# A change to a kernel

A Trainium2 kernel in raw Bass. Each change is traced through the code before it is run; then its result is given, and at the end why.

## The inputs

From the reference program:

~~~python
D_MODEL = 1024
BATCH = 1
SEQ = 256
DEPTH = 1
DEC_BATCH = 8
DEC_SEQ = 8
PAST_LEN = 2048
PAGE_SIZE = 128
MIX_WIDTH = D_MODEL
RET_WIDTH = MIX_WIDTH // 2
RET_HEADS = 4
RET_HEAD_DIM = RET_WIDTH // RET_HEADS
MLSTM_WIDTH = MIX_WIDTH - RET_WIDTH
MLSTM_HEADS = 4
MLSTM_HEAD_DIM = MLSTM_WIDTH // MLSTM_HEADS
CONV_WIDTH = 4
CHUNK = 128
ROPE_BASE = 10000.0
N_EXPERTS = 32
TOP_K = 4
D_FF = D_MODEL
SWIGLU_LIMIT = 7.0
SWIGLU_ALPHA = 1.702
EXPERT_BLOCK = 128
N_MOD = 6
EPS = 1e-6
PROJ_SIZES = (RET_WIDTH, RET_WIDTH, RET_WIDTH, RET_WIDTH, 2 * MLSTM_WIDTH, MLSTM_WIDTH, MLSTM_WIDTH, MLSTM_HEADS, MLSTM_HEADS)
PROJ_COLS = sum(PROJ_SIZES)
kernel_name = 'hybrid_retention_mlstm_moe_step'
_drawn_inputs = setup_inputs
def setup_inputs(seed: int = 0) -> dict:
    key = jax.random.key(seed)
    ks = iter(jax.random.split(key, 32))
    f32 = jnp.float32
    def nrm(shape, scale):
        return jax.random.normal(next(ks), shape, f32) * scale
    return {
        'x_prompt': nrm((BATCH, SEQ, D_MODEL), 1.0),
        'x_sample': nrm((DEC_BATCH, DEC_SEQ, D_MODEL), 1.0),
        'c_prompt': nrm((BATCH, D_MODEL), 1.0),
        'c_sample': nrm((DEC_BATCH, D_MODEL), 1.0),
        'state_ret': nrm((DEPTH, DEC_BATCH, RET_HEADS, RET_HEAD_DIM, RET_HEAD_DIM), 0.5),
        'state_mlstm_c': nrm((DEPTH, DEC_BATCH, MLSTM_HEADS, MLSTM_HEAD_DIM, MLSTM_HEAD_DIM), 0.5),
        'state_mlstm_n': nrm((DEPTH, DEC_BATCH, MLSTM_HEADS, MLSTM_HEAD_DIM), 0.5),
        'state_mlstm_m': nrm((DEPTH, DEC_BATCH, MLSTM_HEADS), 1.0),
        'state_conv': nrm((DEPTH, DEC_BATCH, CONV_WIDTH - 1, 2 * MLSTM_WIDTH), 1.0),
        'w_mod': nrm((DEPTH, D_MODEL, N_MOD * D_MODEL), 0.5 * D_MODEL ** -0.5),
        'b_mod': nrm((DEPTH, N_MOD * D_MODEL), 0.02),
        'g_mix': 1.0 + nrm((DEPTH, D_MODEL), 0.02),
        'g_ffn': 1.0 + nrm((DEPTH, D_MODEL), 0.02),
        'w_in': nrm((DEPTH, D_MODEL, PROJ_COLS), D_MODEL ** -0.5),
        'b_igate': nrm((DEPTH, MLSTM_HEADS), 0.1),
        'b_fgate': jnp.linspace(3.0, 6.0, MLSTM_HEADS, dtype=f32)[None, :] + nrm((DEPTH, MLSTM_HEADS), 0.1),
        'w_conv': nrm((DEPTH, CONV_WIDTH, 2 * MLSTM_WIDTH), CONV_WIDTH ** -0.5),
        'b_conv': nrm((DEPTH, 2 * MLSTM_WIDTH), 0.02),
        'g_ret': 1.0 + nrm((DEPTH, RET_HEADS, RET_HEAD_DIM), 0.02),
        'g_mlstm': 1.0 + nrm((DEPTH, MLSTM_HEADS, MLSTM_HEAD_DIM), 0.02),
        'w_out': nrm((DEPTH, MIX_WIDTH, D_MODEL), MIX_WIDTH ** -0.5),
        'w_router': nrm((DEPTH, D_MODEL, N_EXPERTS), D_MODEL ** -0.5),
        'b_router': nrm((DEPTH, N_EXPERTS), 0.01),
        'w_up': nrm((DEPTH, N_EXPERTS, D_MODEL, 2 * D_FF), D_MODEL ** -0.5),
        'b_up': nrm((DEPTH, N_EXPERTS, 2 * D_FF), 0.02),
        'w_down': nrm((DEPTH, N_EXPERTS, D_FF, D_MODEL), D_FF ** -0.5),
        'b_down': nrm((DEPTH, N_EXPERTS, D_MODEL), 0.02),
        'g_final': 1.0 + nrm((D_MODEL,), 0.02),
    }
def setup_inputs(seed=0):
    import zlib
    import numpy as np
    out = dict(_drawn_inputs(seed))
    spreads = {}
    factors = {'g_ffn': 3.414,
     'g_ret': 7.69,
     'g_mlstm': 8.0,
     'b_router': 5.831,
     'b_up': 8.0,
     'b_down': 33.583,
     'g_final': 9.349}
    for name, (base, spread) in spreads.items():
        noise = np.random.default_rng([zlib.crc32(name.encode()), seed]).standard_normal(out[name].shape)
        drawn = base * np.exp(spread * noise) if base else spread * noise
        out[name] = __import__('jax').numpy.asarray(drawn.astype(out[name].dtype))
    for name, factor in factors.items():
        out[name] = (out[name] * factor).astype(out[name].dtype)
    return out
~~~

## The kernel

This version passes the check below. Parts that the changes do not touch are left out, as marked.

~~~python
import numpy as np
import concourse.bass as bass
from concourse import mybir
from contextlib import ExitStack
D = 1024
KD = D // 128
SEQ, NSEQ, TS = 256, 8, 8
NTOK = SEQ + NSEQ * TS
NT = 3
ROWS = [128, 128, 64]
H = 4
HD = 128
NE = 32
# ... lines 14 to 17 left out
BIG_BLOCK = 128
SIZES = (32, 64, 128)
ROUNDS = -(-NTOK // BIG_BLOCK)
# ... lines 21 to 63 left out
def build(nc, a):
# ... lines 65 to 70 left out
    with ctx:
        WORDS = 53100
        mem = ctx.enter_context(nc.sbuf_tensor("mem", [128, WORDS], F32))
        psum = ctx.enter_context(nc.psum_tensor("psum", [128, 8, 512], F32))
        def at(off, *shape):
            n = int(np.prod(shape))
            assert off + n <= WORDS, (off, shape)
            v = mem[:, off:off + n]
            if len(shape) == 1:
                return v
            names = "abcd"[:len(shape)]
            return v.rearrange(f"p ({' '.join(names)}) -> p {' '.join(names)}",
                               **{k: s for k, s in zip(names, shape)})
# ... lines 84 to 100 left out
        C0 = cursor[0]
        for k, v in tabs.items():
            const_off[k] = take(v.shape[1])
        CW = cursor[0] - C0
# ... lines 105 to 107 left out
        ident = K("ident")
# ... lines 109 to 111 left out
        coefA = at(take(KD * 9), KD, 9)
        coefF = at(take(KD * 9), KD, 9)
# ... lines 114 to 122 left out
        wr = at(take(KD * NE), KD, NE)
        pos = at(take(NT * 33), NT, 33)
        gate = at(take(NT * 33), NT, 33)
        route = at(take(NT * NE), NT, NE)
        brout = at(take(NE), NE)
# ... lines 128 to 144 left out
        hT = at(o, KD, NTOK)
# ... lines 146 to 148 left out
        Pg = at(o + 1024, NT, 128); G = at(o + 1408, NTOK); P = at_bf(o + 1728, NT, 128)
        bsel = at_bf(o + 1920, 128)
        o += KD * NTOK
        modr = at(o, 12, 128)
        bparts = at_bf(o, 3 * D)
        o += 1536
        modT = at(o, 48, 9); o += 432
        o2 = o
        rk = at(o, NT, 512); rv = at(o + 1536, NT, 512); yfin = at(o, NT, D); prow = at(o + 1536, D)
        acc = yfin; o += 3072
        o3 = o
        mo = at(o, NT, 512); rg = at(o + 1536, NT, 512); xin = at(o, NT, D); gateA = xin
        h2p = at_bf(o, 3, NT, D); o += 3072
        o4 = o
        rq = at(o, NT, 512); crow = at(o, D); o += 1536
        gateF = at(o, NT, D)
        gnorm = at(o, 2, 512)
# ... lines 166 to 168 left out
        qkT = at(o, KD, NTOK); o += KD * NTOK
        rT = at(o, KD, NTOK); xnT = rT; o += KD * NTOK
        x2 = at(o5 + 296, NT, D)
        sel = at(o5 + 3368, 4, NTOK)
        xnT2 = at(o5 + 4648, KD, NTOK); lgT = at(o5 + 4648, NTOK)
        gt_ = at(o5 + 3368, 2, 512); sg = at(o5 + 4392, 2, 512); li = at(o5 + 5416, 2, 512)
        actT = at(o5 + 6440, KD, 128); yd = at(o5 + 7464, 2, 512)
# ... lines 176 to 184 left out
        vmask0 = at(o, NSEQ, HD); convrow = at(o, D); lgTm = at(o, NTOK); o += 1024
# ... lines 186 to 193 left out
        brows = at(4 * SLOT, 3 * D)
        def vmask(i):
            return vmask0 if i % 2 == 0 else at(2 * SLOT + 6 * NSEQ * (HD + 1), NSEQ, HD)
# ... lines 197 to 202 stand in the diff
        def tmpA_v(n):
            return tmpA.rearrange("p h j -> p (h j)")[0:n, 0:H * n]
        sems = {}
        def S(name):
            if name not in sems:
                sems[name] = ctx.enter_context(nc.semaphore(name))
            return sems[name]
# ... lines 210 to 222 left out
        def flat(bank0, n):
            return psum[:, bank0:bank0 + -(-n // 512), :].rearrange("p b n -> p (b n)")[:, 0:n]
        def chained(eng, name):
            n = [0]
            def step(ins):
                n[0] += 1
                ins.then_inc(S(name), 1)
                eng.wait_ge(S(name), n[0])
            return step
        COL = {"rq": 0, "rk": 512, "rv": 1024, "rg": 1536, "mqk0": 2048, "mqk1": 2560, "mv": 3072, "mo": 3584}
        CH = (["mod0", "mod1", "mod2", "mod3", "mqk0", "mod4", "mqk1", "mod5", "rq", "mod6", "rk", "mod7",
               "mv", "mod8", "rv", "mod9", "mo", "mod10", "rg", "mod11", "out0", "out1"])
        NCH = len(CH)
# ... lines 236 to 246 left out
        OUTS += [f"xnT{k}" for k in range(KD)]
# ... lines 248 to 264 left out
        GROUPS = [(0, 0), (1, 0), (0, 1), (1, 1), (0, 2), (1, 2)]
        def tok(t):
            return slice(128 * t, 128 * t + ROWS[t])
        block = ctx.enter_context(nc.Block())
        @block.sync
# ... lines 270 to 281 stand in the diff
            def load_state(i):
                src = a["state_mlstm_c"] if i >= H else a["state_ret"]
                sp.dma_start(S0(i)[:, :, 0:HD], src[0][:, i % H].rearrange("b d e -> d b e"))\
                    .then_inc(S(f"S0_in{i}"), 16)
            for c in (2, 3):
                sp.wait_ge(used[c], USES[c])
            for i in range(2, 2 * H):
                load_state(i)
            sp.wait_ge(S("mod_biased"), 12)
            load_state(0)
            load_state(1)
            def expert_chunk(e, c):
                if c < 4:
                    src = a["w_up"][0][e, 256 * c:256 * (c + 1), :].rearrange("(j p) n -> p j n", p=128)
                    dst = at(c * SLOT, 2, 2 * D)
                else:
                    src = a["w_down"][0][e, 512 * (c - 4):512 * (c - 3), :].rearrange("(j p) n -> p j n", p=128)
                    dst = at(c * SLOT, 4, D)
                sp.dma_start(dst, src).then_inc(loaded[c], 16)
            sp.wait_ge(S("S0_out"), 16 * 2 * H)
            for c in (2, 3, 5, 0, 1, 4):
                if c < 4:
                    sp.wait_ge(used[c], USES[c])
                elif c == 5:
                    sp.wait_ge(S("y_ready"), len(GROUPS))
                    sp.wait_ge(S("state_out"), 16 * STORES)
                else:
                    sp.wait_ge(S("bias_split"), 1)
                expert_chunk(0, c)
            with sp.Fori(1, NE) as e:
                for c in range(6):
                    sp.wait_ge(used[c], e + USES[c])
                    expert_chunk(e, c)
            sp.wait_ge(S("counts_ready"), 1)
            most = sp.value_load(counts_i[0:1, NE:NE + 1], min_val=0, max_val=NTOK)
            with sp.If(most > BIG_BLOCK):
                with sp.Fori(1, ROUNDS) as r:
                    with sp.Fori(0, NE) as e:
                        for c in range(6):
                            sp.wait_ge(used[c], r * NE + e + USES[c])
                            expert_chunk(e, c)
            with sp.Else():
                sp.nop()
            sp.wait_ge(S("y_out"), 16 * 2)
# ... lines 326 to 332 stand in the diff
            def take_chunk(n):
                pe.wait_ge(loaded[n % 4], 16 * (n // 4 + 1))
                return slot8(n % 4)
            pe.wait_ge(S("tables_in"), 16)
            pe.wait_ge(S("c_silu"), 1)
            for k in range(KD):
                last = pe.transpose(psum[:, 0, 32 * k:32 * k + 9], crow[0:9, 128 * k:128 * k + 128], ident[0:9, 0:9])
            last.then_inc(S("projected"), 1)
            pe.wait_ge(S("params_in"), 16 * 5)
            for k in range(KD):
                last = pe.transpose(psum[:, 1, 31 * k:31 * k + 31], prow[0:31, 128 * k:128 * k + 128], ident[0:31, 0:31])
            last.then_inc(S("projected"), 1)
            pe.wait_ge(S("nstate_in"), 16)
            pe.transpose(psum[:, 2, 0:32], nrow[0:32, :], ident[0:32, 0:32]).then_inc(S("projected"), 1)
# ... lines 347 to 355 left out
                pe.wait_ge(used[n % 4], n // 4 + 1)
                pe.nop().then_inc(S("projected"), 1)
# ... lines 358 to 366 stand in the diff
                    n = ROWS[t]
                    tri = K("tri") if t < 2 else K("triS")
# ... lines 369 to 377 left out
            SPREADS = {("rv", 0): (0, 0), ("rv", 1): (0, 1), ("mo", 0): (1, 0), ("mo", 1): (1, 1),
                       ("rg", 0): (2, 0), ("rg", 1): (2, 1)}
# ... lines 380 to 385 left out
            for k in range(KD):
                q = Q[f"xnT{k}"]
                bank_free(q)
                for t in range(NT):
                    last = pe.transpose(psum[:, q % BANKS, tok(t)], xin[0:ROWS[t], t, 128 * k:128 * k + 128],
                                        ident[0:ROWS[t], 0:ROWS[t]])
                last.then_inc(S("projected"), 1)
            pe.wait_ge(S("h_ready"), 1)
            for n in range(4, 20):
# ... lines 395 to 465 left out
                if name == "rv":
                    for h in range(2 * H):
                        src = (rq, rk)[h // H]
# ... lines 469 to 482 left out
            def scores(g):
                kind, t = GROUPS[g]
                n = ROWS[t]
                src = qkT if kind else rT
# ... lines 487 to 493 left out
            for g, (kind, t) in enumerate(GROUPS):
                n = ROWS[t]
                w = HD + kind
                src = qkT if kind else rT
# ... lines 498 to 502 left out
                if g:
                    pe.wait_ge(S("combined"), g)
# ... lines 505 to 545 left out
                            last = pe.matmul(psum[:, 0, NSEQ * h:NSEQ * h + NSEQ], km[0:64, 2, 128 * h:128 * h + 128],
                                             K("seqmask")[0:64, :], start=True, stop=True)
                        last.then_inc(S("stateS_done"), 1)
# ... lines 549 to 578 stand in the diff
                    w = take_chunk(20 + u)
                    if i >= 2:
                        pe.wait_ge(S("residual"), i - 1)
                    for k in range(KD):
                        if t < 2:
                            last = pe.matmul(psum[:, 6 + u, :], hT[:, k, tok(t)], w[:, k, :],
                                             start=(k == 0), stop=(k == KD - 1))
                            continue
                        for v in range(2):
                            last = pe.matmul(psum[64 * v:64 * v + 64, 6 + u, 0:256], hT[:, k, tok(t)],
# ... lines 589 to 593 left out
            gate_rows(KD + 6, 10)
            pe.wait_ge(S("xn2_ready"), 3)
            i = KD + 12
            for k in range(KD):
                pe.wait_ge(S("evac2"), i - 5)
                for t in range(NT):
                    last = pe.transpose(psum[:, i % 6, tok(t)], yfin[0:ROWS[t], t, 128 * k:128 * k + 128],
                                        ident[0:ROWS[t], 0:ROWS[t]])
                last.then_inc(S("proj2"), 1)
                i += 1
            pe.wait_ge(S("h2_ready"), 1)
            for k in range(KD):
                last = pe.matmul(psum[0:32, 6, 0:NTOK], wr[:, k, :], hT[:, k, :], start=(k == 0), stop=(k == KD - 1))
            last.then_inc(S("routerT"), 1)
            for t in range(NT):
                pe.wait_ge(S("evac2"), KD * 2 + 12)
# ... lines 610 to 689 left out
            def scatter(it, t):
# ... lines 691 to 697 left out
                last.then_inc(S("scattered"), 1)
            def expert(r, e, it, count, count_next):
# ... lines 700 to 705 left out
                pe.wait_ge(S("added"), 3 * it + 1)
# ... lines 707 to 711 left out
                pe.wait_ge(S("added"), 3 * it + 2)
                for t in range(NT):
                    n = ROWS[t]
                    last = pe.transpose(psum[:, 7, tok(t)], Pg[0:n, t, :], ident[0:n, 0:n])
                last.then_inc(S("Pg_turned"), 1)
                scatter(it, 2)
                pe.wait_ge(S("added"), 3 * it + 3)
                by_size(pe, count, lambda slots: down(it, slots))
            def last_scatter(its):
                pe.wait_ge(S("G_ready"), its + 1)
                pe.wait_ge(S("y_copied"), its + 1)
                pe.wait_ge(S("added"), 3 * its + 1)
                for t in range(NT):
                    if t == 2:
                        pe.wait_ge(S("added"), 3 * its + 2)
                    scatter(its, t)
# ... lines 728 to 730 left out
            with pe.Fori(0, NE) as e:
                count = pe.value_load(counts_i[0:1, bass.ds(e, 1)], min_val=0, max_val=NTOK)
                count_next = pe.value_load(counts_i[0:1, bass.ds(e + 1, 1)], min_val=0, max_val=NTOK)
                expert(0, e, e, count, count_next)
            most = pe.value_load(counts_i[0:1, NE:NE + 1], min_val=0, max_val=NTOK)
            with pe.If(most > BIG_BLOCK):
                with pe.Fori(1, ROUNDS) as r:
                    gather(r * (NE + 1), None)
                    with pe.Fori(0, NE) as e:
                        expert(r, e, r * NE + e, None, None)
                last_scatter(NE * ROUNDS)
            with pe.Else():
                last_scatter(NE)
        @block.scalar
        def _(act):
            for dst, src in ((prow[0:4, :], a["w_conv"][0]), (prow[4:5, :], a["b_conv"]),
                             (prow[5:6, :], a["g_mix"]), (prow[6:7, :], a["g_ffn"]),
# ... lines 748 to 753 stand in the diff
            act.dma_start(wg[:, :, :], a["w_in"][0][:, 4096:4104].rearrange("(k p) n -> p k n", p=128)).then_inc(S("small_in"), 16)
            act.dma_start(igf[:, 0:4], a["b_igate"][0].partition_broadcast(128)).then_inc(S("small_in"), 16)
            act.dma_start(igf[:, 4:8], a["b_fgate"][0].partition_broadcast(128)).then_inc(S("small_in"), 16)
            act.dma_start(wr[:, :, :], a["w_router"][0].rearrange("(k p) n -> p k n", p=128)).then_inc(S("small_in"), 16)
            act.dma_start(brout, a["b_router"][0].partition_broadcast(128)).then_inc(S("small_in"), 16)
# ... lines 759 to 766 stand in the diff
                act.wait_ge(S("projected"), Q[name] + 1)
                for dst, src in pairs[:-1]:
                    act.copy(dst, src)
# ... lines 770 to 777 left out
            junk = at(o5, D)
            for t in range(NT):
                if t:
                    act.wait_ge(S("squares"), t)
                act.activation(junk[0:ROWS[t], :], xin[0:ROWS[t], t, :], ACT.Square,
# ... lines 783 to 785 left out
            def evac_modT(n):
                src = psum[:, bq(f"modT{n}"), 0:128].rearrange("p (t c) -> p t c", t=4)[:, :, 0:9]
                evac(f"modT{n}", [(modT[:, 4 * n:4 * n + 4, :], src)])
# ... lines 789 to 792 left out
            for k in range(KD):
                evac(f"xnT{k}", [(xnT[:, k, :], psum[:, bq(f"xnT{k}"), 0:NTOK])])
# ... lines 795 to 808 left out
            for n in range(4, 20):
# ... lines 810 to 818 left out
                else:
                    for t in range(NT):
# ... lines 821 to 827 left out
                        if t < 2:
                            src = psum[:, b, :]
                            if name == "mv":
                                src = src.rearrange("p (h e) -> p h e", h=4)
                            evac(f"{name}_{t}", [(dst(128, 0, 512), src)])
                        else:
                            pairs = []
                            for u in range(2):
                                src = psum[64 * u:64 * u + 64, b, 0:256]
                                if name == "mv":
                                    src = src.rearrange("p (h e) -> p h e", h=2)
# ... lines 839 to 845 left out
                if name == "mv":
                    act.wait_ge(S("conv_done"), 1)
                    act.activation(qkT.rearrange("p k t -> p (k t)"), qkT.rearrange("p k t -> p (k t)"),
                                   ACT.Silu).then_inc(S("qk_ready"), 1)
# ... lines 850 to 861 left out
                if name == "mo":
                    act.wait_ge(S("evacuated"), Q["mo_2"] + 1)
                    for t in range(NT):
                        last = act.activation(mo[0:ROWS[t], t, :], mo[0:ROWS[t], t, :], ACT.Sigmoid)
                    last.then_inc(S("gate_act"), 1)
                    decays(1)
                if name == "rg":
                    act.wait_ge(S("evacuated"), Q["rg_2"] + 1)
                    for t in range(NT):
                        last = act.activation(rg[0:ROWS[t], t, :], rg[0:ROWS[t], t, :], ACT.Silu)
# ... lines 872 to 893 left out
            act.copy(tmpB[0:4, 1, :], psum[0:4, 0, 128:256]).then_inc(S("n_copied"), 1)
            act.wait_ge(S("n_copied"), 1)
            act.dma_start(a["n_s"][0].rearrange("b h d -> (b h) d"), tmpB[0:32, 0, :]).then_inc(S("state_out"), 16)
# ... lines 897 to 915 stand in the diff
                act.activation(yd.rearrange("p u n -> p (u n)")[0:ROWS[t], :], x2[0:ROWS[t], t, :], ACT.Square,
                               accum_out=ss[0:ROWS[t], 3 + t:4 + t]).then_inc(S("squares"), 1)
            for t in range(NT):
                for u in range(2):
                    evac2(i, gateF[0:ROWS[t], t, 512 * u:512 * u + 512], ROWS[t])
                    i += 1
            for k in range(KD):
                evac2(i, xnT2[:, k, :], 128, NTOK)
                i += 1
            act.wait_ge(S("routerT"), 1)
            act.copy(lgT[0:32, :], psum[0:32, 6, 0:NTOK]).then_inc(S("lgT_ready"), 1)
            for t, part in SPLIT:
                n = ROWS[t]
                if part == 0:
                    act.wait_ge(S("h2_rows"), t + 1)
                    src = flat(2 * (t % 2), D)[0:n]
                else:
                    act.wait_ge(S(f"rest{part - 1}"), t + 1)
                    src = yfin[0:n, t, :]
                act.copy(h2p[0:n, part, t, :], src).then_inc(S(f"part{part}"), 1)
# ... lines 936 to 940 left out
            def copy_gathered(i, count):
                def copy(slots):
                    act.wait_ge(S("gathered"), i + 1)
                    act.copy(xg[:, :, 0:slots], flat(4, D).rearrange("p (k s) -> p k s", k=KD)[:, :, 0:slots])\
                       .then_inc(S("xg_ready"), 1)
                by_size(act, count, copy)
            def expert(r, e, it, count, count_next):
                ig = r * (NE + 1) + e
                def sigmoid(slots):
                    n = 8 * slots
                    act.wait_ge(S("gate_ready"), it + 1)
                    act.activation(sg.rearrange("p u n -> p (u n)")[:, 0:n], gt_.rearrange("p u n -> p (u n)")[:, 0:n],
                                   ACT.Sigmoid, scale=1.702).then_inc(S("sig_ready"), 1)
                def turned(slots):
                    n = 8 * slots
                    act.wait_ge(S("act_turned"), it + 1)
                    act.copy(actT.rearrange("p j s -> p (j s)")[:, 0:n], flat(0, n)).then_inc(S("actT_ready"), 1)
# ... lines 958 to 961 left out
                act.wait_ge(S("scattered"), 3 * it + 3)
                act.copy(G, psum[:, 7, 0:NTOK]).then_inc(S("G_ready"), 1)
                act.wait_ge(used[4], it + 1)
                act.wait_ge(used[5], it + 1)
                act.copy(yd.rearrange("p u n -> p (u n)"), flat(2, D)).then_inc(S("y_copied"), 1)
# ... lines 967 to 970 left out
            with act.Fori(0, NE) as e:
                count = act.value_load(counts_i[0:1, bass.ds(e, 1)], min_val=0, max_val=NTOK)
                count_next = act.value_load(counts_i[0:1, bass.ds(e + 1, 1)], min_val=0, max_val=NTOK)
                expert(0, e, e, count, count_next)
            most = act.value_load(counts_i[0:1, NE:NE + 1], min_val=0, max_val=NTOK)
            with act.If(most > BIG_BLOCK):
                with act.Fori(1, ROUNDS) as r:
                    copy_gathered(r * (NE + 1), None)
                    with act.Fori(0, NE) as e:
# ... lines 980 to 991 stand in the diff
            act.wait_ge(S("y_final"), 3)
            act.dma_start(a["y_sample"].rearrange("b t d -> (b t) d"), x2[0:64, 2, :]).then_inc(S("y_out"), 16)
# ... lines 994 to 997 left out
        def _(pool):
            step = chained(pool, "pool_step")
# ... lines 1000 to 1010 left out
            def rstd(out, src, scale):
                step(pool.tensor_scalar(out, src, scale, EPS, ALU.mult, ALU.add))
                return pool.tensor_tensor(out, out, halves[0:out.shape[0], 0:out.shape[1]], ALU.pow)
            pool.wait_ge(S("squares"), 3)
            rstd(rs[:, 0:3], ss[:, 0:3], 1.0 / D).then_inc(S("rstd_ready"), 1)
            def mod_bias(n):
                pool.wait_ge(S("evacuated"), Q[f"mod{n}"] + 1)
                pool.tensor_tensor(modr[:, n, :], modr[:, n, :], bmod[:, n, :], ALU.add).then_inc(S("mod_biased"), 1)
# ... lines 1019 to 1049 left out
            pool.wait_ge(S("mod_biased"), 11)
# ... lines 1051 to 1066 left out
            pool.wait_ge(S("mod_biased"), 12)
# ... lines 1068 to 1089 left out
            pool.wait_ge(S("y_ready"), len(GROUPS))
            pool.wait_ge(S("state_out"), 16 * STORES)
            pool.wait_ge(S("S0_out"), 16 * 2 * H)
            for q in range(4):
                pool.dma_start(brows[32 * q:32 * q + 32, 0:2 * D], a["b_up"][0]).then_inc(S("brows_in"), 16)
                pool.dma_start(brows[32 * q:32 * q + 32, 2 * D:3 * D], a["b_down"][0]).then_inc(S("brows_in"), 16)
            pool.wait_ge(S("squares"), 6)
            rstd(rs[:, 0:3], ss[:, 3:6], 1.0 / D).then_inc(S("rstd_ready"), 1)
# ... lines 1098 to 1106 left out
            pool.memset(yd, 0.0)
# ... lines 1108 to 1116 left out
            def pick_bias(e):
                col = bass.ds(e, 1) if not isinstance(e, int) else slice(e, e + 1)
                pool.tensor_copy(bsel, K("biasrow")[:, col].to_broadcast([128, 128])).then_inc(S("bsel_ready"), 1)
            pick_bias(0)
            with pool.Fori(0, NE) as e:
                expert(0, e, e)
            pool.wait_ge(S("counts_ready"), 1)
            most = pool.value_load(counts_i[0:1, NE:NE + 1], min_val=0, max_val=NTOK)
            with pool.If(most > BIG_BLOCK):
                with pool.Fori(1, ROUNDS) as r:
                    with pool.Fori(0, NE) as e:
                        expert(r, e, r * NE + e)
            with pool.Else():
                pool.nop()
            for t in range(NT):
                pool.wait_ge(S("squares"), 7 + t)
                n = ROWS[t]
                rstd(rs[0:n, t:t + 1], ss[0:n, t:t + 1], 1.0 / D).then_inc(S("rstd3"), 1)
        @block.vector
        def _(dve):
            step = chained(dve, "dve_step")
            TT, TSC, STT = dve.tensor_tensor, dve.tensor_scalar, dve.scalar_tensor_tensor
            dve.wait_ge(S("rstd_ready"), 1)
# ... lines 1140 to 1146 stand in the diff
                    TSC(hT[:, k, 0:SEQ], src[:, k, 0:SEQ], coef[:, k, 0:1], modT[:, n0 + k, 0:1], ALU.mult, ALU.add)
                def seqs(v):
                    return v[:, :, SEQ:NTOK].rearrange("p k (b t) -> p k b t", b=NSEQ)
                def cols(v):
                    return v.unsqueeze(3).to_broadcast([128, KD, NSEQ, TS])
# ... lines 1152 to 1158 stand in the diff
                for k in range(KD):
                    wj = parT[:, k, j:j + 1]
                    outs = (qkT[:, k, 0:SEQ], qkT[:, k, SEQ:NTOK].rearrange("p (b t) -> p b t", b=NSEQ))
                    ins = (xpp[:, k, j:j + SEQ], xps[:, k, :, j:j + TS])
                    for y, x in zip(outs, ins):
                        if j == 0:
                            last = TSC(y, x, wj, parT[:, k, 4:5], ALU.mult, ALU.add)
                        else:
                            last = STT(y, x, wj, y, ALU.mult, ALU.add)
                if j < 3:
# ... lines 1169 to 1174 stand in the diff
                for t in range(NT):
                    n = ROWS[t]
# ... lines 1177 to 1185 left out
                    last = TT(v[:, :, 1, :], ta[0:n, :, 1, :], tb[0:n, :, 1, :], ALU.add)
# ... lines 1187 to 1192 left out
            TT(gt["ipre"], gtok[:, :, 0:4], igf[:, 0:4].unsqueeze(1).to_broadcast([128, NT, H]), ALU.add)
            step(TT(gt["fpre"], gtok[:, :, 4:8], igf[:, 4:8].unsqueeze(1).to_broadcast([128, NT, H]), ALU.add))
            STT(gt["fabs"], gt["fpre"], -1.0, gt["fpre"], ALU.mult, ALU.max).then_inc(S("fabs_ready"), 1)
            dve.wait_ge(S("fexp"), 1)
            TSC(gt["fabs"], gt["fabs"], 1.0, None, ALU.add).then_inc(S("fabs_ready"), 1)
# ... lines 1198 to 1205 left out
            def diagonal(v, n):
                return TT(square_view(tmpA, n), ident[0:n, 0:n].unsqueeze(1).to_broadcast([n, H, n]),
# ... lines 1208 to 1307 left out
            def combine(g):
# ... lines 1309 to 1313 left out
                if t == 0:
                    dve.tensor_copy(cv, pair_view(1, n, w)).then_inc(S("combined"), 1)
                else:
# ... lines 1317 to 1320 left out
                    TT(cv, cv, pair_view(1, n, w), ALU.add).then_inc(S("combined"), 1)
                dve.wait_ge(S("combined"), g + 1)
# ... lines 1323 to 1342 left out
            def norm_end(g):
# ... lines 1344 to 1354 left out
                TT(z, nrm[0:n], z, ALU.mult).then_inc(S("y_ready"), 1)
# ... lines 1356 to 1358 left out
            for g in range(len(GROUPS)):
                more = g + 1 < len(GROUPS)
                samples = more and GROUPS[g + 1][1] == 2
# ... lines 1362 to 1372 left out
            dve.wait_ge(S("evac2"), KD + 6)
            for t in range(NT):
                n = ROWS[t]
                for u in range(2):
                    i = 2 * t + u
                    dve.wait_ge(S("outproj"), i + 1)
                    xs = x2[0:n, t, 512 * u:512 * u + 512]
                    ga = gateA[0:n, t, 512 * u:512 * u + 512]
# ... lines 1381 to 1387 left out
                    TT(xs, xs, ga, ALU.add).then_inc(S("residual"), 1)
            dve.wait_ge(S("rstd_ready"), 2)
            for t in range(NT):
# ... lines 1391 to 1397 stand in the diff
                rest = yfin[0:n, t, :]
                before = rest if part else flat(2 * (t % 2), D)[0:n]
# ... lines 1400 to 1402 left out
            leave_rest(0, 1)
            dve.wait_ge(S("logits"), 1)
# ... lines 1405 to 1414 stand in the diff
            leave_rest(2, 1)
            for t in range(NT):
# ... lines 1417 to 1423 left out
            for k in range(4):
                for t in range(NT):
# ... lines 1426 to 1428 left out
                    else:
                        last = STT(route[0:n, t, :], K("eidx")[0:n, :], idxf[0:n, t, k:k + 1], route[0:n, t, :],
                                   ALU.is_equal, ALU.add)
# ... lines 1432 to 1436 left out
            for t in range(NT):
                n = ROWS[t]
                last = TT(pos[0:n, t, 0:NE], psum[0:n, 6, 32 * t:32 * t + 32], route[0:n, t, :], ALU.mult)
            step(last)
            step(TSC(pos, pos, -1.0, None, ALU.add))
            step(dve.tensor_copy(counts[:, 0:NE], psum[:, 6, 96:128]))
            step(dve.reduce_max(counts[:, NE:NE + 1], counts[:, 0:NE], X))
# ... lines 1444 to 1454 left out
            def expert(r, e, it, count):
                ig = r * (NE + 1) + e
# ... lines 1457 to 1466 left out
                def swiglu(slots):
                    n = 8 * slots
                    g_, s_, l_ = (v.rearrange("p u n -> p (u n)")[:, 0:n] for v in (gt_, sg, li))
                    gate_in = flat(0, n)
                    lin_in = psum[:, 0, 256:512] if slots == 32 else flat(slots // 64, n)
# ... lines 1472 to 1476 left out
                    STT(l_, l_, 1.0, g_, ALU.add, ALU.mult).then_inc(S("lin_gated"), 1)
# ... lines 1478 to 1482 left out
                add_scattered(it)
            def add_scattered(it):
                for t in range(NT):
                    dve.wait_ge(S("scattered"), 3 * it + t + 1)
                    v = acc[:, t, :] if t < 2 else acc[:, 2, 0:512]
# ... lines 1488 to 1493 stand in the diff
            for t in range(NT):
                n = ROWS[t]
# ... lines 1496 to 1498 left out
                step(TSC(gate[0:n, t, 0:NE], pexp[0:n, t, :], nmax[0:n, t:t + 1], None, ALU.mult))
            for part in range(3):
                dve.wait_ge(S(f"part{part}"), NT)
            dve.memset(acc, 0.0).then_inc(S("added"), 1)
            dve.wait_ge(S("added"), 1)
            with dve.Fori(0, NE) as e:
                count = dve.value_load(counts_i[0:1, bass.ds(e, 1)], min_val=0, max_val=NTOK)
                expert(0, e, e, count)
            most = dve.value_load(counts_i[0:1, NE:NE + 1], min_val=0, max_val=NTOK)
            with dve.If(most > BIG_BLOCK):
                with dve.Fori(1, ROUNDS) as r:
# ... lines 1510 to 1524 stand in the diff
                dve.wait_ge(S("rstd3"), t + 1)
                STT(x2[0:n, t, :], x2[0:n, t, :], rs[0:n, t:t + 1], gfin.rearrange("p u n -> p (u n)")[0:n, :],
                    ALU.mult, ALU.mult).then_inc(S("y_final"), 1)
_OUTS = [("y_prompt", (1, SEQ, D)), ("y_sample", (NSEQ, TS, D)),
         ("ret_p", (1, 1, H, HD, HD)), ("c_p", (1, 1, H, HD, HD)), ("n_p", (1, 1, H, HD)), ("m_p", (1, 1, H)),
         ("conv_p", (1, 1, 3, D)),
         ("ret_s", (1, NSEQ, H, HD, HD)), ("c_s", (1, NSEQ, H, HD, HD)), ("n_s", (1, NSEQ, H, HD)),
         ("m_s", (1, NSEQ, H)), ("conv_s", (1, NSEQ, 3, D))]
def kernel(**inputs):
# ... lines 1534 to 1543 left out
    give("tables", np.concatenate(list(constant_tables().values()), axis=1))
    give("selectors", gate_selectors())
# ... lines 1546 to 1550 left out
~~~

## The check

Each version is built for the chip and then run in the instruction-level simulator with its race detector on. The run must end, and the outputs must be finite and agree with the reference within bounds. A version can fail by a data race, a semaphore race, a deadlock, NaN or inf, wrong values, a read of memory that it has not written, or a refusal by the build. The simulator fills memory that was never written with NaN and refuses most reads of bytes that still belong to an earlier tile.

## Change 1, to the kernel above

~~~diff
--- before.py
+++ after.py
@@ -197,6 +197,7 @@
         def S0(i):
             return S0_near[:, i] if i < 2 else at(2 * SLOT + (i - 2) * NSEQ * (HD + 1), NSEQ, HD + 1)
         SMALL, STORES = 14, 6
+        EARLY = 3
         SPLIT = [(0, 0), (1, 0), (0, 1), (2, 0), (1, 1), (0, 2), (2, 1), (1, 2), (2, 2)]
         def square_view(v, n):
             return v.rearrange("p h j -> p (h j)")[0:n, 0:H * n].rearrange("p (h j) -> p h j", h=H)
@@ -270,12 +271,14 @@
         def _(sp):
             sp.dma_start(crow[0:1, :], a["c_prompt"]).then_inc(S("c_in"), 16)
             sp.dma_start(crow[1:9, :], a["c_sample"]).then_inc(S("c_in"), 16)
-            sp.dma_start(at(C0, CW), a["tables"]).then_inc(S("tables_in"), 16)
-            for n in range(2):
+            sp.dma_start(ident, a["tables"][:, 0:128]).then_inc(S("tables_in"), 16)
+            for n in range(3):
                 sp.dma_start(slot8(n), chunk_source(CH[n])).then_inc(loaded[n], 16)
             sp.dma_start(xin[:, 0:2, :], a["x_prompt"][0].rearrange("(t p) d -> p t d", p=128)).then_inc(S("x_in"), 16)
             sp.dma_start(xin[0:64, 2, :], a["x_sample"].rearrange("b t d -> (b t) d")).then_inc(S("x_in"), 16)
-            for n in range(2, NCH):
+            for n in range(3, NCH):
+                if n == 6:
+                    sp.dma_start(at(C0 + 128, CW - 128), a["tables"][:, 128:CW]).then_inc(S("more_tables_in"), 16)
                 if n >= 4:
                     sp.wait_ge(used[n % 4], n // 4)
                 sp.dma_start(slot8(n % 4), chunk_source(CH[n])).then_inc(loaded[n % 4], 16)
@@ -326,7 +329,6 @@
             sp.wait_ge(S("state_out"), 16 * STORES)
         @block.tensor
         def _(pe):
-            chunk_n = [0]
             def bank_free(q):
                 if q >= BANKS:
                     pe.wait_ge(S("evacuated"), q - BANKS + 1)
@@ -358,9 +360,8 @@
             def mod_transposed(n):
                 q = Q[f"modT{n}"]
                 bank_free(q)
-                pe.wait_ge(S("mod_biased"), MODB.index(n) + 1)
+                pe.wait_ge(S("mod_biased"), n + 1)
                 pe.transpose(psum[:, q % BANKS, 0:128], modr[:, n, :], ident).then_inc(S("projected"), 1)
-            MODB = list(range(12))
             def cumulate():
                 pe.wait_ge(S("logf_ready"), 1)
                 for t in range(NT):
@@ -549,30 +550,36 @@
             pe.wait_ge(S("carriedS"), 2 * H)
             pe.transpose(psum[0:32, 0, 0:128], nT[:, 1, :], ident)
             pe.transpose(psum[0:4, 0, 128:256], Cst[:, 1, :, HD], ident).then_inc(S("n_rows"), 1)
-            pe.wait_ge(S("y_ready"), 6)
-            for k in range(KD):
-                if k == 0:
-                    pe.wait_ge(S("n_copied"), 1)
-                if k >= 6:
-                    pe.wait_ge(S("evac2"), k - 5)
+            def turn_mixed(k, i):
                 y = (rg, mo)[k // H]
+                if i >= 6:
+                    pe.wait_ge(S("evac2"), i - 5)
                 for t in range(NT):
-                    last = pe.transpose(psum[:, k % 6, tok(t)], y[0:ROWS[t], t, 128 * (k % H):128 * (k % H) + 128],
+                    last = pe.transpose(psum[:, i % 6, tok(t)], y[0:ROWS[t], t, 128 * (k % H):128 * (k % H) + 128],
                                         ident[0:ROWS[t], 0:ROWS[t]])
                 last.then_inc(S("proj2"), 1)
             def gate_rows(i0, n0):
                 i = i0
                 for t in range(NT):
                     for n in range(2):
-                        pe.wait_ge(S("evac2"), i - 5)
+                        if i >= 6:
+                            pe.wait_ge(S("evac2"), i - 5)
                         for u in range(4):
                             last = pe.matmul(psum[0:ROWS[t], i % 6, 128 * u:128 * u + 128], sel[:, u, tok(t)],
                                              modr[:, n0 + n, :], start=True, stop=True)
                         last.then_inc(S("proj2"), 1)
                         i += 1
+            pe.wait_ge(S("y_ready"), 5)
+            pe.wait_ge(S("combined"), 6)
+            pe.wait_ge(S("n_copied"), 1)
+            for k in range(EARLY):
+                turn_mixed(k, k)
             pe.wait_ge(S("sel_in"), 16)
-            gate_rows(KD, 4)
-            pe.wait_ge(S("evac2"), KD)
+            gate_rows(EARLY, 4)
+            pe.wait_ge(S("y_ready"), 6)
+            for k in range(EARLY, KD):
+                turn_mixed(k, k + 6)
+            pe.wait_ge(S("evac2"), KD + 6)
             for t in range(NT):
                 for u in range(2):
                     i = 2 * t + u
@@ -748,6 +755,8 @@
                              (prow[7:31, :], a["state_conv"][0].rearrange("b j n -> (b j) n"))):
                 act.dma_start(dst, src).then_inc(S("params_in"), 16)
             act.dma_start(nrow[0:32, :], a["state_mlstm_n"][0].rearrange("b h d -> (b h) d")).then_inc(S("nstate_in"), 16)
+            act.wait_ge(S("c_in"), 32)
+            act.activation(crow[0:9, :], crow[0:9, :], ACT.Silu).then_inc(S("c_silu"), 1)
             for t in range(4):
                 src = a["b_mod"][0].rearrange("(n t j) -> t n j", t=4, j=128)[t]
                 act.dma_start(bmod[32 * t:32 * t + 32, :, :], src.partition_broadcast(32)).then_inc(S("bmod_in"), 16)
@@ -759,8 +768,6 @@
             act.dma_start(m0all[:, :, :], a["state_mlstm_m"][0].partition_broadcast(128)).then_inc(S("small_in"), 16)
             for b in range(NSEQ):
                 act.dma_start(m0tok[TS * b:TS * b + TS, :], a["state_mlstm_m"][0][b].partition_broadcast(TS)).then_inc(S("small_in"), 16)
-            act.wait_ge(S("c_in"), 32)
-            act.activation(crow[0:9, :], crow[0:9, :], ACT.Silu).then_inc(S("c_silu"), 1)
             def bank(q, n=128):
                 return psum[0:n, q % BANKS, :]
             def evac(name, pairs):
@@ -897,19 +904,23 @@
             act.dma_start(a["n_p"][0, 0], tmpB[0:4, 1, :]).then_inc(S("state_out"), 16)
             act.wait_ge(S("stateS_done"), 8)
             act.wait_ge(S("qmask_ready"), 8)
+            act.dma_start(sel.rearrange("p u t -> p (u t)"), a["selectors"]).then_inc(S("sel_in"), 16)
             act.dma_start(x2[:, 0:2, :], a["x_prompt"][0].rearrange("(t p) d -> p t d", p=128)).then_inc(S("x2_in"), 16)
             act.dma_start(x2[0:64, 2, :], a["x_sample"].rearrange("b t d -> (b t) d")).then_inc(S("x2_in"), 16)
-            act.dma_start(sel.rearrange("p u t -> p (u t)"), a["selectors"]).then_inc(S("sel_in"), 16)
             def evac2(i, dst, n, cols=512):
                 act.wait_ge(S("proj2"), i + 1)
                 act.copy(dst, psum[0:n, i % 6, 0:cols]).then_inc(S("evac2"), 1)
-            for k in range(KD):
+            for k in range(EARLY):
                 evac2(k, hT[:, k, :], 128, NTOK)
-            i = KD
+            i = EARLY
             for t in range(NT):
                 for u in range(2):
                     evac2(i, gateA[0:ROWS[t], t, 512 * u:512 * u + 512], ROWS[t])
                     i += 1
+            act.wait_ge(S("y_ready"), len(GROUPS))
+            for k in range(EARLY, KD):
+                evac2(i, hT[:, k, :], 128, NTOK)
+                i += 1
             for t in range(NT):
                 act.wait_ge(S("residual"), 2 * t + 2)
                 act.wait_ge(S("squares"), 3 + t)
@@ -980,12 +991,11 @@
                         expert(r, e, r * NE + e, None, None)
             with act.Else():
                 act.nop()
-            act.wait_ge(S("moe_done"), 1)
             act.dma_start(gfin.rearrange("p u n -> p (u n)"), a["g_final"].partition_broadcast(128)).then_inc(S("gfin_in"), 16)
             for t in range(NT):
                 act.wait_ge(S("x3_ready"), t + 1)
                 act.wait_ge(S("squares"), 6 + t)
-                act.activation(yd.rearrange("p u n -> p (u n)")[0:ROWS[t], :], x2[0:ROWS[t], t, :], ACT.Square,
+                act.activation(gt_.rearrange("p u n -> p (u n)")[0:ROWS[t], :], x2[0:ROWS[t], t, :], ACT.Square,
                                accum_out=ss[0:ROWS[t], t:t + 1]).then_inc(S("squares"), 1)
             act.wait_ge(S("y_final"), 2)
             act.dma_start(a["y_prompt"][0].rearrange("(t p) d -> p t d", p=128), x2[:, 0:2, :]).then_inc(S("y_out"), 16)
@@ -1140,7 +1150,7 @@
             for t in range(NT):
                 TSC(xin[0:ROWS[t], t, :], xin[0:ROWS[t], t, :], rs[0:ROWS[t], t:t + 1], None, ALU.mult)\
                     .then_inc(S("xn_ready"), 1)
-            def modulate(src, coef, shift, n0, g_row, sem):
+            def modulate(src, coef, n0, g_row, sem):
                 step(STT(coef, modT[:, n0 + 8:n0 + 16, :], 1.0,
                          parT[:, :, g_row:g_row + 1].to_broadcast([128, KD, 9]), ALU.add, ALU.mult))
                 for k in range(KD):
@@ -1152,7 +1162,7 @@
                 step(TT(seqs(hT), seqs(src), cols(coef[:, :, 1:9]), ALU.mult))
                 TT(seqs(hT), seqs(hT), cols(modT[:, n0:n0 + 8, 1:9]), ALU.add).then_inc(S(sem), 1)
             dve.wait_ge(S("evacuated"), Q[f"xnT{KD - 1}"] + 1)
-            modulate(xnT, coefA, None, 0, 5, "h_ready")
+            modulate(xnT, coefA, 0, 5, "h_ready")
             dve.wait_ge(S("evacuated"), Q["mqk1_3"] + 1)
             dve.wait_ge(S("xps_ready"), 1)
             for j in range(4):
@@ -1169,6 +1179,7 @@
                     step(last)
                 else:
                     last.then_inc(S("conv_done"), 1)
+            dve.wait_ge(S("more_tables_in"), 16)
             ta = tmpA.rearrange("p h (u j) -> p h u j", u=2)
             tb = tmpB.rearrange("p h (u j) -> p h u j", u=2)
             for m, (name, z) in enumerate((("rq", rq), ("rk", rk))):
@@ -1391,7 +1402,7 @@
                 TSC(yfin[0:ROWS[t], t, :], x2[0:ROWS[t], t, :], rs[0:ROWS[t], t:t + 1], None, ALU.mult)\
                     .then_inc(S("xn2_ready"), 1)
             dve.wait_ge(S("evac2"), 2 * KD + 12)
-            modulate(xnT2, coefF, None, 24, 6, "h2_ready")
+            modulate(xnT2, coefF, 24, 6, "h2_ready")
             def leave_rest(t, part):
                 n = ROWS[t]
                 dve.wait_ge(S(f"part{part}"), t + 1)
@@ -1405,10 +1416,10 @@
             for t in range(NT):
                 n = ROWS[t]
                 TT(logit[0:n, t, :], psum[0:n, 7, 32 * t:32 * t + 32], brout[0:n, :], ALU.add)\
-                    .then_inc(S("dve_r"), 1)
+                    .then_inc(S("logits_biased"), 1)
             leave_rest(2, 0)
             leave_rest(1, 1)
-            dve.wait_ge(S("dve_r"), NT)
+            dve.wait_ge(S("logits_biased"), NT)
             for t in range(NT):
                 last = dve.max(top8[0:ROWS[t], t, :], logit[0:ROWS[t], t, :])
             step(last)
@@ -1488,6 +1499,24 @@
                     src = flat((6, 4, 6)[t], D if t < 2 else 512)
                     TT(v, v, src, ALU.add).then_inc(S("added"), 1)
                 dve.wait_ge(S("added"), 3 * it + 4)
+            def finish(its):
+                step(dve.tensor_copy(acc[0:64, 2, 512:D], acc[64:128, 2, 0:512]))
+                for t in range(NT):
+                    n = ROWS[t]
+                    step(TT(acc[0:n, t, :], acc[0:n, t, :], gateF[0:n, t, :], ALU.mult))
+                    step(TT(x2[0:n, t, :], x2[0:n, t, :], acc[0:n, t, :], ALU.add))
+                for t in range(NT):
+                    n = ROWS[t]
+                    dve.wait_ge(S("scattered"), 3 * its + t + 1)
+                    if t < 2:
+                        TT(acc[:, t, :], flat(6 - 2 * t, D), gateF[:, t, :], ALU.mult).then_inc(S("added"), 1)
+                        dve.wait_ge(S("added"), 3 * its + 2 + t)
+                    else:
+                        for u in range(2):
+                            cols = slice(512 * u, 512 * u + 512)
+                            last = TT(acc[0:64, 2, cols], psum[64 * u:64 * u + 64, 6, :], gateF[0:64, 2, cols], ALU.mult)
+                        step(last)
+                    TT(x2[0:n, t, :], x2[0:n, t, :], acc[0:n, t, :], ALU.add).then_inc(S("x3_ready"), 1)
             one_hot(0, 0, 0)
             dve.wait_ge(S("route_ready"), 1)
             dve.wait_ge(S("softmax_exp"), 1)
@@ -1510,15 +1539,9 @@
                     one_hot(r, 0, r * (NE + 1))
                     with dve.Fori(0, NE) as e:
                         expert(r, e, r * NE + e, None)
-                add_scattered(NE * ROUNDS)
+                finish(NE * ROUNDS)
             with dve.Else():
-                add_scattered(NE)
-            dve.tensor_copy(acc[0:64, 2, 512:D], acc[64:128, 2, 0:512]).then_inc(S("moe_done"), 1)
-            dve.wait_ge(S("moe_done"), 1)
-            for t in range(NT):
-                n = ROWS[t]
-                step(TT(acc[0:n, t, :], acc[0:n, t, :], gateF[0:n, t, :], ALU.mult))
-                TT(x2[0:n, t, :], x2[0:n, t, :], acc[0:n, t, :], ALU.add).then_inc(S("x3_ready"), 1)
+                finish(NE)
             dve.wait_ge(S("gfin_in"), 16)
             for t in range(NT):
                 n = ROWS[t]
~~~

### Trace

1. Hunks in order.
 - `EARLY = 3` is added.
 - sync: the tables load is split. `ident` goes on `tables_in`, the rest on `more_tables_in` at n == 6. Three chunks go first instead of two.
 - tensor: `chunk_n` and `MODB` are dropped, and the wait becomes `n + 1`.
 - tensor: `turn_mixed(k, i)` now runs for k 0..2, then `gate_rows(EARLY, 4)`, then k 3..7 at i = k + 6. It touches banks i % 6, `proj2`, `evac2`, `rg`, `mo`.
 - scalar: the `c_silu` activation moves up and the `sel` DMA moves before the `x2` DMAs.
 - scalar: the evac2 order is three `hT`, six `gateA`, five `hT`.
 - scalar: the `moe_done` wait is dropped, and the final Square scratch goes to `gt_` instead of `yd`.
 - vector: `modulate` loses an unused argument, a `more_tables_in` wait is added, and `dve_r` is renamed.
 - vector: `finish(its)` replaces the last `add_scattered` and the gating after it.

2. Are all table readers ordered after the second DMA? `ident` takes 128 columns and the remainder goes to `at(C0 + 128, CW - 128)`, so together they cover CW provided ident is the first table; that definition is left out. PE uses `K("tri")` in `cumulate` after `logf_ready`, and the gate arithmetic that leads to it stands in the vector stream behind `dve.wait_ge(S("more_tables_in"), 16)`. `K("seqmask")` comes later still. The use of `K("biasrow")` by Pool comes after `y_ready` 6, also downstream. Readers in left-out lines cannot be judged.

3. Does the chunk stream keep its counts? n = 0, 1, 2 increment `loaded[0..2]`; n = 3 has no wait and increments `loaded[3]`. n = 4 waits `used[0]` >= 1. At n = 6 the table DMA is issued first, then `used[2]` >= 1. n = 21 waits `used[1]` >= 5. `take_chunk(n)` needs 16 * (n // 4 + 1), the same numbers, and no second increment of one `loaded` is in flight. `MODB.index(n)` equalled n for 0..11, so `n + 1` is the same value.

4. Can the moved Silu hang? ACT waits `c_in` 32, which two sync DMAs issued with no wait supply. PE waits `c_silu` 1 as before. ACT only issues its remaining parameter DMAs later, and the Silu depends on none of them.

5. PE indices in the new mixed phase: transposes i = 0, 1, 2; gate rows i = 3..8; transposes i = 9..13 (k + 6 for k = 3..7). ACT consumes the same numbering: 0..2, then 3..8, then 9..13. For i = 3, 4, 5 no evac2 wait is needed, since banks 3 to 5 are new to this phase; `combined` 6 releases the pair reads of group 5. i = 6 waits `evac2` >= 1, i = 9 waits >= 4, i = 13 waits >= 8. The final wait `KD + 6` = 14 equals the total. No deadlock appears in the numbering.

6. Are the inputs of the early transposes ready? k = 0..2 gives `(rg, mo)[0]`, so `rg`. GROUPS holds kind 0 at indices 0, 2, 4, and `y_ready` 5 covers 0..4. The retention half is final, so these three reads are closed.

7. Where do the gate rows land? ACT writes `gateA[0:ROWS[t], t, 512 * u:...]`. The layout line reads `mo = at(o, NT, 512); rg = at(o + 1536, NT, 512); xin = at(o, NT, D); gateA = xin`. In words from o3:
 - `mo` t = 0, 1, 2 is 0..511, 512..1023, 1024..1535.
 - `rg` t = 0, 1, 2 is 1536..2047, 2048..2559, 2560..3071.
 - `gateA`: i = 3 is 0..511, i = 4 is 512..1023, i = 5 is 1024..1535, i = 6 is 1536..2047, i = 7 is 2048..2559, i = 8 is 2560..3071.

 The gate therefore covers all of `mo` and `rg`. In the old order its first write was index 8, which waited `proj2` 9, so all eight transposes had finished reading.

8. Is anything still using those words? First DVE: group 5 is (1, 2), and its `norm_end(5)` ends with `TT(z, nrm[0:n], z, ALU.mult).then_inc(S("y_ready"), 1)`. The slice definition of z is left out, but `turn_mixed` reads this result from `mo[0:64, 2, :]`, words 1024..1535. ACT's copy i = 5 writes those words on partitions 0..127. It waits `proj2` 6, and PE posts that after `y_ready` 5, `combined` 6, `n_copied` and `sel_in`. None of these follows `norm_end(5)`: ACT's `y_ready` 6 wait stands after the gate copies, and PE's stands after `gate_rows`. The printed waits leave the ACT write and the DVE access unordered.

9. Next PE: `turn_mixed(3, 9)` reads `rg[.., 0, 384:512]`, words 1920..2047, which ACT copy i = 6 writes. PE has waited `evac2` >= 4 for this index, which covers copies 0..3; the earlier gate wait at i = 8 needed only >= 3. Copy 6 needs `proj2` 7 only. So that pair is unordered too, in a different place. k = 3 with t = 1, 2 meets copies 7 and 8 the same way.

10. Even with a lucky order the values suffer. Copy 3 finished before `turn_mixed(4, 10)` (which needs `evac2` >= 5), and that transpose reads `mo` t = 0, words 0..127, now gate values. The transposed mixer output of `mo` would be gate rows, finite and wrong. That is certain as well, but it shows only when the outputs are compared.

11. The `sel` DMA has the same two waits before it (`stateS_done` 8, `qmask_ready` 8), and only its place relative to `x2` changes. Nothing new reads it before `sel_in`.

12. `finish`: t = 0 reads `flat(6, D)`, banks 6 and 7, after `scattered` 3*its + 1. Its TT takes `added` to 3*its + 2, which lets PE scatter t = 2 into bank 6. t = 1 reads `flat(4, D)`, banks 4 and 5, and takes `added` to 3*its + 3, matching the wait 3*its + 2 + t. t = 2 reads bank 6 in halves of 64 partitions with one PSUM input each, which is legal on VectorE. `acc * gateF` is added before reuse and each step is waited. PE's `added` 3*its + 1 is met by the memset plus 3 per expert.

13. With `moe_done` gone, `gfin` is loaded earlier. Its address is left out, so overlap with `yd`, still read by the last scatter, cannot be judged. The Square's scratch moved to `gt_`, whose last expert's reads end with the activation turn. `x3_ready` still gates the data.

14. Weighing: steps 8 and 9 give unordered accesses through the alias of `gateA` with `mo` and `rg`, on every schedule as far as the wait graph goes. The wrong values of step 10 would come behind them. The forecast is that the race detector stops the run in the mixed phase, between ACT's gate copy and DVE's last normalisation or PE's later transposes.

Verdict before the run: it fails with a data race (chance of passing: 4 in 100).

### Result

The version failed with a data race.

~~~text
RaceCondition: Single-core race (core 0)
WRITE(mem) without proper synchronization with prior op WRITE(mem) which is DVE instruction #316, but this WRITE is only synchronized with DVE instructions through #299.
Prior Instruction I-3848 : DVE TensorTensor wait:S[dve_step]>=61 out=[dt.float32@mem_set+37829:[[53100, 64], [1, 512]]] in=[dt.float32@mem_set+30745:[[53100, 64], [1, 512]], dt.float32@mem_set+37829:[[53100, 64], [1, 512]]] op=AluOpType.mult  update:S[y_ready]++1
Current Instruction I-2860 : ACT TensorCopy wait:S[proj2]>=6 out=[dt.float32@mem_set+37829:[[53100, 128], [1, 512]]] in=[dt.float32@psum_set+2560:[[4096, 128], [1, 512]]]  update:S[evac2]++1
~~~

## Trying a fix

Step 8 found it: I-2860 is gate copy i = 5, waiting proj2 6; I-3848 is norm_end(5), writing mo at 37829. gateA needs separate storage; dead yfin fits. Also, finish builds eight dve_step waits in If, leaving Else eight counts ahead: its chain needs a fresh count.

~~~diff
--- before.py
+++ after.py
@@ -158,5 +158,5 @@
         acc = yfin; o += 3072
         o3 = o
-        mo = at(o, NT, 512); rg = at(o + 1536, NT, 512); xin = at(o, NT, D); gateA = xin
+        mo = at(o, NT, 512); rg = at(o + 1536, NT, 512); xin = at(o, NT, D); gateA = yfin
         h2p = at_bf(o, 3, NT, D); o += 3072
         o4 = o
@@ -1501,4 +1501,5 @@
                 dve.wait_ge(S("added"), 3 * it + 4)
             def finish(its):
+                step = chained(dve, "finish_step")
                 step(dve.tensor_copy(acc[0:64, 2, 512:D], acc[64:128, 2, 0:512]))
                 for t in range(NT):
~~~

gateA now takes the 3072 words of rk and rv. combined 6 and stateS_done 8 likely close their readers, and yfin's first write follows all residual reads through squares 6 and rstd_ready 2. No allocation grows. Both branches start finish_step at zero, and only one runs, so the hidden Else deadlock goes; one semaphore is added. The risks are a left-out late reader of rk or rv, and the left-out address of gfin. Passing is more likely than not. Chance of passing: 80 in 100.

The patched version passed the check.

The run confirms that `rk` and `rv` can hold the gate on the simulated schedule; the patched version was not run on a chip. The patch cures the alias and gives up no part of the change: no wait is added. That late readers of those words are closed was a guess at left-out lines, which the race detector did not contradict. The counter hunk was not tested alone, and the result does not show which branch ran.

## Why change 1 failed

Words that two names share need an order between the last access through one and the first write through the other. This follows from the race detector and from `gateA = xin` over `mo` and `rg`. The alias stood in the passing kernel too: there PE waited `y_ready` 6, and `gate_rows(KD, 4)` followed all eight transposes.

The second rule is that `chained` counts when the kernel is built, while its semaphore counts what runs. A helper that steps it in both branches of a run-time If must start each branch from the count that its semaphore holds on entry. The patch does this with a count from zero on a semaphore of its own; restarting the count on `dve_step` would let the waits pass at once. Before the change the gating stood once, behind the If.

A chip would be harmed by the overlap. The Trainium skill's architecture overview calls unsynchronised concurrent access to the same memory a real hazard. Besides, by the code's own waits, `turn_mixed(4, 10)` needs `evac2` >= 5, so it reads `mo` for t = 0 after copy 3 has overwritten it (not run).

The trace in hindsight. The forecast was right. Step 8 decided it: it named copy 5, words 1024 to 1535 and `norm_end(5)`, the pair in the message.

Step 12 closes `finish` with "each step is waited", but the counts waited for are reached only in the If branch. `finish` is built twice, and one call makes 1 + 6 + 1 = 8 `step` calls. The Else copy therefore waits for values that the untaken If never posts, and that path would hang behind the race (not run).

Steps 9 and 10 recount correctly. The patched version has neither of their faults, since `gateA` has left `mo` and `rg`. Steps 2, 8 and 13 lean on left-out lines, and step 8's address is now confirmed. The failing run stopped before the `gfin` load and left the doubt of step 13 open; the patched version keeps that load as it is and passed with the race detector on.

To carry over. When a producer is moved ahead of a wait, expand its destination through every alias to word ranges, and check each range against the last writer and the readers which that wait had covered. Where a helper with a Python-side semaphore counter is built in both branches of a run-time If, recount the waits of the second branch.
